# A change to a kernel

A Trainium2 kernel in raw Bass. Each change is traced through the code before it is run; then its result is given, and at the end why.

## The inputs

From the reference program:

~~~python
D_MODEL = 1024
BATCH = 1
SEQ = 256
DEPTH = 2
N_A = DEPTH // 2
N_B = DEPTH - N_A
N_DENSE = (DEPTH + 1) // 2
N_MOE = DEPTH // 2
GLA_HEADS = 4
GLA_DK = D_MODEL // 2 // GLA_HEADS
GLA_DV = D_MODEL // GLA_HEADS
GLA_QK = GLA_HEADS * GLA_DK
GLA_V = GLA_HEADS * GLA_DV
GLA_GATE_RANK = 16
GLA_GATE_NORM = 16.0
GLA_CHUNK = 64
GLA_IN = 2 * GLA_QK + GLA_V + GLA_GATE_RANK + GLA_V
SB_HEADS = 8
SB_HEAD_DIM = D_MODEL // SB_HEADS
SB_BLOCK = 128
FFN_DIM = 2816
N_EXPERTS = 8
TOP_K = 2
EXPERT_DIM = 3584
RMS_EPS = 1e-6
HEAD_DIM = 64
A_HEADS = 16
A_WIDTH = A_HEADS * HEAD_DIM
DILATED_PAIRS = ((128, 1), (512, 4), (2048, 16))
B_HEADS = D_MODEL // (2 * HEAD_DIM)
B_QK_WIDTH = 2 * B_HEADS * HEAD_DIM
B_V_DIM = 2 * HEAD_DIM
B_WIDTH = B_HEADS * B_V_DIM
IN_WIDTHS = (A_WIDTH, A_WIDTH, A_WIDTH, A_WIDTH,
             B_QK_WIDTH, B_QK_WIDTH, B_WIDTH, B_WIDTH,
             D_MODEL, D_MODEL)
IN_TOTAL = sum(IN_WIDTHS)
ROPE_THETA = 500000.0
ROPE_DIM = HEAD_DIM // 4
def setup_inputs(seed=0):
    out = dict(first_inputs(seed))
    for name, value in second_inputs(seed + 1).items():
        if name != "x":
            out[name + "_2"] = value
    return out
def setup_inputs(seed=0):
    import zlib
    import numpy as np
    out = dict(_drawn_inputs(seed))
    spreads = {}
    factors = {'norm_w_2': 3.996, 'lambda_k1_2': 3.127, 'subln_w_2': 8.0}
    for name, (base, spread) in spreads.items():
        noise = np.random.default_rng([zlib.crc32(name.encode()), seed]).standard_normal(out[name].shape)
        drawn = base * np.exp(spread * noise) if base else spread * noise
        out[name] = jnp.asarray(drawn.astype(out[name].dtype))
    for name, factor in factors.items():
        out[name] = (out[name] * factor).astype(out[name].dtype)
    return out
~~~

## The kernel

This version passes the check below. Parts that the changes do not touch are left out, as marked.

~~~python
import math
from contextlib import ExitStack, nullcontext
import concourse.bass as bass
from concourse import mybir
F32 = mybir.dt.float32
F32R = mybir.dt.float32r
I32 = mybir.dt.int32
ALU = mybir.AluOpType
ACT = mybir.ActivationFunctionType
AX = mybir.AxisListType.X
P = 128
D = 1024
S = 256
TT = S // P
KC = D // P
EPS = 1e-6
SUB_EPS = 1e-5
GLA_H, GLA_DK, GLA_DV, GLA_C, GLA_RANK = 4, 128, 256, 64, 16
# ... lines 19 to 24 left out
N_PAIRS = N_EXPERTS // 2
# ... lines 26 to 29 left out
A_H, A_HD = 16, 64
B_H, B_HD = 8, 64
NEG = -1e30
SLOT = 4 * 512
SPLIT = 3
# ... lines 35 to 38 left out
G_ATTN0, G_FFN0, G_KV, G_ATTN1, G_FFN1, G_HY0, G_HY1 = (KC * i for i in range(7))
G_BGATE = 7 * KC
G_HEAD = G_BGATE + GLA_H
# ... lines 42 to 51 left out
def room(ctx, nc, name, shape, dt=F32):
    tensor = ctx.enter_context(nc.sbuf_tensor(name, shape, dt))
    rest = -(-(-math.prod(shape[1:]) // 8) * 32) % LINE
    if rest:
        ctx.enter_context(nc.sbuf_tensor(name + "_rest", [P, rest // 4], F32))
    return tensor
class Sem:
    def __init__(self, nc, ctx, name):
        self.sem = ctx.enter_context(nc.semaphore(name))
        self.base = 0
# ... lines 62 to 65 left out
class Sems:
    def __init__(self, K, names):
        self.of = {}
        for n in names:
            shared = names[n] if isinstance(names, dict) else n
            if shared not in K.sems:
                K.sems[shared] = Sem(K.nc, K.ctx, shared)
            self.of[n] = K.sems[shared]
# ... lines 74 to 80 left out
class Stream:
    def __init__(self, nc, ctx, prefix, high, low):
        self.nc, self.ctx, self.prefix, self.high, self.low = nc, ctx, prefix, high, low
        self.rounded = ctx.enter_context(nc.semaphore(prefix + "rounded"))
        self.split = ctx.enter_context(nc.semaphore(prefix + "split"))
        self.rounded_first = ctx.enter_context(nc.semaphore(prefix + "rounded_first"))
        self.split_first = ctx.enter_context(nc.semaphore(prefix + "split_first"))
        self.used = ctx.enter_context(nc.semaphore(prefix + "used"))
        self.landing = {}
        self.landed = {}
        self.last = {}
        self.tiles = []
        self.parts = {}
        self.issued = 0
        self.cursor = {"act": 0, "dve": 0}
        self.taken = 0
        self.slot = 0
        self.first_half = None
# ... lines 99 to 110 left out
        self.last[name] = n
# ... lines 112 to 117 left out
        (dst, src), = self.parts[0][0]
# ... lines 119 to 121 left out
        (dst, src), = self.parts.pop(0)[0]
# ... lines 123 to 133 left out
    def round_tile(self, act, place, memory, landed, value, before, first_half=None):
# ... lines 135 to 161 left out
    def operand(self, place, cols):
        return self.high[:, place, cols], self.low[:, place, cols]
# ... lines 164 to 169 left out
def build(nc, I, out, stop=None, cap=CAP):
    with ExitStack() as ctx:
        K = Core()
        K.nc, K.I, K.ctx, K.cap = nc, I, ctx, cap
        K.block = ctx.enter_context(nc.Block())
        def sb(name, shape, dt=F32):
            return room(ctx, nc, name, shape, dt)
        K.h = sb("h", [P, TT, D])
        K.xT = (sb("xT_high", [P, KC, S], F32R), sb("xT_low", [P, KC, S], F32R))
        K.xn = sb("xn", [P, TT, D])
        K.ring = sb("ring", [P, RING, SLOT])
        high, low = sb("w_high", [P, SPLIT, SLOT], F32R), sb("w_low", [P, SPLIT, SLOT], F32R)
        K.consts = sb("consts_sb", [P, N_CONST])
        K.stat, K.sums, K.sums2 = sb("stat", [P, 4, TT]), sb("sums", [P, 2, TT]), sb("sums_again", [P, 2, TT])
        K.rstd, K.rstd1 = sb("rstd", [P, TT]), sb("rstd_first", [P, TT])
        K.bank = [ctx.enter_context(nc.psum_tensor(f"bank{i}", [P, 512], F32)) for i in range(8)]
        K.W = Stream(nc, ctx, "w_", high, low)
        K.s_x00, K.s_x01, K.s_half, K.s_x1, K.s_ident, K.s_consts, K.s_out = (ctx.enter_context(nc.semaphore(n)) for n in ("x_loaded_00", "x_loaded_01", "first_half_landed", "x_loaded_1", "ident_loaded", "consts_loaded", "out_stored"))
        K.mm, K.evac_act, K.evac_dve = (Sem(nc, ctx, n) for n in ("matmul", "evac_act", "evac_dve"))
        K.norm = {n: Sem(nc, ctx, n) for n in ("sumsq", "var", "std", "rstd", "xT_psum", "xT_high", "xT_low", "rowed", "sumsq2", "chain_norm", "std2",
                                               "h_scaled", "scaled_first", "scaled")}
        K.norm["chain"] = K.norm["chain_norm"]
        K.wr = tuple(sb("route_w_" + n, [P, KC, N_EXPERTS], F32R) for n in ("high", "low"))
        K.s_wr_high, K.s_wr_low = (ctx.enter_context(nc.semaphore("route_w_" + n)) for n in ("rounded", "rest"))
        K.gains_twice = sb("gains_twice", [P, KC])
        K.s_twice = ctx.enter_context(nc.semaphore("gains_twice"))
        K.w_router = sb("w_router", [P, KC, N_EXPERTS])
        K.s_router = ctx.enter_context(nc.semaphore("moe_router_loaded"))
        K.s_rows = ctx.enter_context(nc.semaphore("rows_loaded"))
        K.s_rowed = ctx.enter_context(nc.semaphore("rows_times_norm"))
        K.row_of_norm, K.row_last = sb("row_of_norm", [P, D]), sb("row_last", [P, D])
        K.lam_in = sb("lam_in", [P, 2, 4, B_HD])
        K.sems = {}
# ... lines 203 to 207 left out
        K.hy = K.sems
        K.const = lambda name: K.consts[:, C_AT[name][0]:C_AT[name][0] + C_AT[name][1]]
        K.ident = K.const("ident")
        K.gains = K.const("gains")
        K.slots = [(i, K.ring[:, i, :]) for i in range(RING)]
        before_hybrid = ctx.enter_context(ExitStack())
        wide = room(before_hybrid, nc, "ring_wide", [P, RING_WIDE - RING, SLOT], F32)
        K.slots_wide = K.slots + [(RING + i, wide[:, i, :]) for i in range(RING_WIDE - RING)]
        plan_weights(K)
        load_inputs(K)
        turn = gla(K, start_turn(K))
        with ExitStack() as shared:
            K.sb_u = room(shared, nc, "sb_u", [P, TT, 3 * D], F32)
            K.xq = tuple(room(shared, nc, "sb_xq_" + n, [P, KC, S], F32R) for n in ("high", "low"))
            turn = ffn(K, turn)
            turn = stick_breaking(K, turn)
        turn = moe(K, turn)
        before_hybrid.close()
        turn = hybrid(K, 0, turn)
        hybrid(K, 1, turn)
        store(K, out)
def load_inputs(K):
    with nullcontext(K.block) as block:
# ... lines 231 to 234 left out
        def _(sync):
            x = K.I["x"].rearrange("b (t p) d -> p (b t) d", p=P)
            sync.dma_start(K.h[:, 0, 0:512], x[:, 0, 0:512]).then_inc(K.s_x00, 16)
            K.W.issue_first(sync, K.s_half)
            sync.dma_start(K.h[:, 1, 0:512], x[:, 1, 0:512]).then_inc(K.s_x01, 16)
            K.W.issue_second(sync)
            K.W.issue(sync, 0, 2)
            sync.dma_start(K.h[:, :, 512:D], x[:, :, 512:D]).then_inc(K.s_x1, 16)
            K.W.issue(sync, 0)
            sync.dma_start(K.consts[:, P + N_GAINS:], K.I["consts"][:, P + N_GAINS:]).then_inc(K.s_consts, 16)
def load_rows(K, sync):
    for n, row in (("ffn_norm_1", K.row_of_norm), ("final_norm_w_2", K.row_last)):
        sync.dma_start(row[:], K.I[n].partition_broadcast(P)).then_inc(K.s_rows, 16)
    for layer in range(2):
        for i, n in enumerate(("lambda_q1_2", "lambda_k1_2", "lambda_q2_2", "lambda_k2_2")):
# ... lines 250 to 256 stand in the diff
        with nullcontext(K.block) as block:
            @block.tensor
            def _(pe):
                def work(n):
                    for _ in range(n):
                        K.nc.tensor.matmul(K.bank[3][:, 0:2 * P], warm[:, 0:P], warm[:, P:], start=True, stop=True)
# ... lines 263 to 265 left out
                turn.pe(pe, 0, (0,))
                work(2)
                turn.pe(pe, 0, (1,))
# ... lines 269 to 278 left out
            def _(dve):
                K.nc.vector.memset(warm[:], 1.0).then_inc(s_warm, 1)
                dve.wait_ge(K.s_ident, 16)
                K.nc.vector.tensor_tensor(K.gains_twice[:], K.gains[:, G_LAST:G_LAST + KC], K.gains[:, G_HY0:G_HY0 + KC], ALU.mult).then_inc(K.s_twice, 1)
# ... lines 283 to 286 left out
def store(K, out):
    with nullcontext(K.block) as block:
        @block.sync
        def _(sync):
            dst = out.rearrange("b (t p) d -> p (b t) d", p=P)
# ... lines 292 to 298 left out
def plan_proj(K, name, n, slots, head=False, given=0):
# ... lines 300 to 307 left out
SB_BLOCKS = ((0, 0), (1, D), (3, 512), (4, D + 512), (2, 2 * D), (5, 2 * D + 512))
def plan_weights(K):
    I, wide = K.I, K.slots_wide
    K.t_gla = plan_proj(K, "gla_in_tiles", 6, wide, True)
    K.t_gla_out = plan_proj(K, "gla_out_tiles", 2, wide, True)
    K.t_ffn = {u: K.W.plan(wide, tile_parts(I["ffn_tiles"][i])) for i, u in enumerate(step_order(FFN_STEPS))}
    K.t_sb = [K.W.plan(wide, tile_parts(I["sb_in_tiles"][2 * SB_BLOCKS[j][0] + half])) for j, half in tile_order(6, True)]
    K.t_sb_out = plan_proj(K, "sb_out_tiles", 2, wide, True)
    K.W.slot, K.t_moe = 0, len(K.W.tiles)
    for u in range(RING_WIDE):
        K.W.plan(wide, tile_parts(pair_tile(K, 0, u)))
def wait_all(eng, waits):
    for sem, n in waits:
        eng.wait_ge(sem, n)
def wait_projected_before(K, eng, beside):
# ... lines 323 to 349 stand in the diff
        return self.targets[j][0][:, 4 * n + c:4 * n + c + 1]
    def act(self, act, n, ts=range(TT)):
        K = self.K
        for j, (_, dst) in enumerate(self.targets):
            for t in ts:
                if j:
                    self.wait(act, "xT_low", self.part(n, j - 1, t))
# ... lines 357 to 376 stand in the diff
            act.wait_ge(*self.ready(n, t))
            cols = slice(512 * n, 512 * (n + 1))
            K.nc.scalar.activation(K.xn[:, t, cols] if scratch is None else scratch[t][:], K.h[:, t, cols], ACT.Square, accum_out=K.sums[:, n, t:t + 1]).then_inc(K.norm["sumsq"].sem, 1)
# ... lines 380 to 385 left out
    def total(self, dve):
        self.wait(dve, "sumsq", 4)
        self.K.nc.vector.scalar_tensor_tensor(out=self.K.stat[:, 0, :], in0=self.K.sums[:, 0, :], scalar=EPS * D, in1=self.K.sums[:, 1, :],
                                              op0=ALU.add, op1=ALU.add).then_inc(self.K.norm["var"].sem, 1)
    def root(self, act):
        self.wait(act, "var", 1)
        self.K.nc.scalar.activation(self.K.stat[:, 1, :], self.K.stat[:, 0, :], ACT.Sqrt, scale=1.0 / D).then_inc(self.K.norm["std"].sem, 1)
    def inverse(self, dve):
        self.wait(dve, "std", 1)
        self.K.nc.vector.reciprocal(self.K.rstd[:], self.K.stat[:, 1, :]).then_inc(self.K.norm["rstd"].sem, 1)
class LastNorm(Turn):
    def __init__(self, K, ready, row):
        self.row = row
        Turn.__init__(self, K, [], (), ready)
        for name, n in (("rowed", 3), ("scaled_first", 2), ("scaled", 2)):
            sem = K.norm[name]
            self.base[name] = sem.base
    def times_row(self, dve, n, ts=range(TT)):
        K = self.K
        for t in ts:
            self.wait(dve, "sumsq", 2 * n + t + 1)
            cols = slice(512 * n, 512 * (n + 1))
            K.nc.vector.tensor_tensor(K.h[:, t, cols], K.h[:, t, cols], self.row[:, cols], ALU.mult).then_inc(K.norm["rowed"].sem, 1)
    def total(self, dve):
        self.times_row(dve, 1, (0,))
        Turn.total(self, dve)
    def scale_first(self, act):
        K = self.K
        for n in range(2):
            self.wait(act, "rowed", 2 * n + 1)
            cols = slice(512 * n, 512 * (n + 1))
            K.nc.scalar.activation(K.h[:, 0, cols], K.h[:, 0, cols], ACT.Copy, scale=K.rstd[:, 0:1]).then_inc(K.norm["scaled_first"].sem, 1)
    def scale_second(self, dve):
        K = self.K
        self.wait(dve, "rowed", 2)
        K.nc.vector.tensor_scalar(K.h[:, 1, 0:512], K.h[:, 1, 0:512], K.rstd[:, 1:2], None, ALU.mult).then_inc(K.norm["scaled"].sem, 1)
# ... lines 422 to 429 stand in the diff
            self.base[name] = sem.base
            sem.close(n)
    def times_row(self, dve, n):
        K = self.K
        for t in range(TT):
            self.wait(dve, "xT_psum", 2 * n + t + 1)
            self.wait(dve, "sumsq", 2 * n + t + 1)
            cols = slice(512 * n, 512 * (n + 1))
            K.nc.vector.tensor_tensor(K.h[:, t, cols], K.h[:, t, cols], self.row[:, cols], ALU.mult).then_inc(K.norm["rowed"].sem, 1)
    def squares_again(self, act, n):
        K = self.K
        for t in range(TT):
            self.wait(act, "rowed", 2 * n + t + 1)
            cols = slice(512 * n, 512 * (n + 1))
            K.nc.scalar.activation(K.xn[:, t, cols], K.h[:, t, cols], ACT.Square, accum_out=K.sums2[:, n, t:t + 1]).then_inc(K.norm["sumsq2"].sem, 1)
    def inverse(self, dve):
        K, n = self.K, 0
        def then(ins):
            nonlocal n
            n += 1
            ins.then_inc(K.norm["chain"].sem, 1)
            self.wait(dve, "chain", n)
        self.wait(dve, "std", 1)
# ... lines 453 to 462 left out
        K = self.K
# ... lines 464 to 466 left out
        K.nc.vector.tensor_tensor(K.rstd[:], K.stat[:, 3, :], K.rstd1[:], ALU.mult).then_inc(K.norm["rstd"].sem, 1)
# ... lines 468 to 479 left out
    def late(self, dve):
        K = self.K
        for t in range(TT):
            for n in range(2):
                cols = slice(512 * n, 512 * (n + 1))
                K.nc.vector.tensor_scalar(K.h[:, t, cols], K.h[:, t, cols], K.rstd1[:, t:t + 1], None, ALU.mult).then_inc(K.norm["h_scaled"].sem, 1)
# ... lines 486 to 488 left out
def project(K, blocks, lhs, dst=None, head=None, tail=None, lhs_ready=(), target=lambda j: 0, between=None):
    nc, W = K.nc, K.W
# ... lines 491 to 493 left out
    lhs = lhs if isinstance(lhs, list) else [lhs] * n
    add = dst is None
    if add:
        assert n == 2
        dst = lambda j, t: K.h[:, t, 512 * j:512 * (j + 1)]
    order = tile_order(n, head)
    with nullcontext(K.block) as block:
# ... lines 501 to 504 left out
        def _(pe):
            wait_all(pe, lhs_ready)
            for v, (j, half) in enumerate(order):
                tile = first + v
                for t, evac in enumerate((K.evac_act, K.evac_dve)):
                    if j >= 2 and half == 0:
                        pe.wait_ge(evac.sem, evac.at(j - 1))
# ... lines 512 to 519 stand in the diff
                        last.then_inc(K.mm.sem, 1)
                if head and v == 0:
                    head.pe(pe, 1)
                if tail and (j, half) == (1, 0):
                    tail.pe(pe, 0)
        @block.scalar
        def _(act):
# ... lines 527 to 529 left out
            for v, (j, half) in enumerate(order):
# ... lines 531 to 538 left out
                if half == 1 and not add:
                    act.wait_ge(K.mm.sem, K.mm.at(j + 1))
                    nc.scalar.activation(dst(j, 0), K.bank[(2 * j) % 4][:], ACT.Copy, scale=K.rstd[:, 0:1]).then_inc(K.evac_act.sem, 1)
                W.prepare(act, "act", first + v + 1 + SPLIT)
        @block.vector
        def _(dve):
# ... lines 545 to 547 left out
            for v, (j, half) in enumerate(order):
# ... lines 549 to 559 left out
                if half == 1:
                    if add:
                        dve.wait_ge(K.mm.sem, K.mm.at(j + 1))
                        nc.vector.tensor_tensor(dst(j, 0), K.bank[(2 * j) % 4][:], dst(j, 0), ALU.add).then_inc(K.evac_act.sem, 1)
                    dve.wait_ge(W.used, first + v + 1)
                    b = K.bank[(2 * j + 1) % 4]
                    if add:
                        nc.vector.tensor_tensor(dst(j, 1), b[:], dst(j, 1), ALU.add).then_inc(K.evac_dve.sem, 1)
                    else:
                        nc.vector.tensor_scalar(dst(j, 1), b[:], K.rstd[:, 1:2], None, ALU.mult).then_inc(K.evac_dve.sem, 1)
                W.prepare(dve, "dve", first + v + 1 + SPLIT)
    for s in (K.mm, K.evac_act, K.evac_dve):
        s.close(n)
# ... lines 573 to 580 stand in the diff
        last = matmul3(nc, bank[:], tuple(x[:, kk, t * P:(t + 1) * P] for x in lhs), W.operand(place, slice(k * 512, (k + 1) * 512)),
                       start=(kk == 0), stop=(kk == KC - 1))
    return last
def transposes(nc, K, bank, srcs, width=P):
    for j, src in enumerate(srcs):
        last = nc.tensor.transpose(bank[:, j * width:(j + 1) * width], src, K.ident)
    return last
def gla(K, head):
    nc, W, B = K.nc, K.W, K.bank
    first, first_out = K.t_gla[0], K.t_gla_out[0]
    order = tile_order(6, True)
    assert first == W.taken == 0 and first_out == 12
    W.taken += 16
    with ExitStack() as ctx:
        def sb(name, shape):
            return room(ctx, nc, name, shape, F32)
        def sem(name):
            return K.ctx.enter_context(nc.semaphore(name))
        U = sb("gla_u", [P, TT, 2 * GLA_QK + 2 * GLA_V])
# ... lines 600 to 624 left out
        pair = lambda b: b[:].rearrange("p (h s) -> p h s", h=2)
# ... lines 626 to 630 left out
        tail = Turn(K, [(K.gains[:, G_FFN0:G_FFN0 + KC], K.xT)], ((4, 5), (6, 7)),
                    lambda n, t: ((K.evac_dve.sem, in_dve + 6 + n + 1) if t else (K.evac_act.sem, in_act + 6 + n + 1)))
# ... lines 633 to 640 left out
        def projected(eng, j):
            eng.wait_ge(K.evac_act.sem, in_act + j + 1)
            eng.wait_ge(K.evac_dve.sem, in_dve + j + 1)
        with nullcontext(K.block) as block:
# ... lines 645 to 652 left out
            def _(pe):
                def tile_in(tile, t):
                    j, half = order[tile]
                    if j >= 2 and half == 0:
                        evac, base = ((K.evac_act, in_act), (K.evac_dve, in_dve))[t]
                        pe.wait_ge(evac.sem, base + j - 1)
# ... lines 659 to 666 stand in the diff
                        last.then_inc(K.mm.sem, 1)
                def low_rank():
                    pe.wait_ge(K.s_consts, 16)
                    pe.wait_ge(ev["diag"], ev.at("diag", TT))
# ... lines 671 to 674 left out
                    for c in range(KC):
                        last = matmul3(nc, B[4][0:GLA_RANK, 0:S], tuple(w[:, c, :] for w in w_lr3), tuple(x[:, c, :] for x in K.xT),
                                       start=(c == 0), stop=(c == KC - 1))
# ... lines 678 to 701 left out
                def kv(g, n):
# ... lines 703 to 708 left out
                    t, part = n // 2, slice((n % 2) * GLA_C, (n % 2 + 1) * GLA_C)
# ... lines 710 to 787 left out
            def _(act):
# ... lines 789 to 814 left out
                def y_high(g, t):
                    act.wait_ge(ev["ogT"], ev.at("ogT", out_index(g, t)))
                    act.wait_ge(W.used, 11 + g)
                    for c in range(2):
                        ins = nc.scalar.activation(K.xT[0][:, 4 * g + c:4 * g + 4:2, t * P:(t + 1) * P], quad(B[YT_BANK[g, t]])[:, c:4:2, :], ACT.Copy,
                                                   scale=K.gains[:, G_HEAD + c:G_HEAD + c + 1])
# ... lines 821 to 875 left out
            def _(dve):
# ... lines 877 to 915 left out
                def y_low(g, t):
                    dve.wait_ge(ev["oT_high"], ev.at("oT_high", out_index(g, t)))
                    for c in range(2):
                        part = (slice(None), slice(4 * g + c, 4 * g + 4, 2), slice(t * P, (t + 1) * P))
# ... lines 920 to 1015 left out
def ffn(K, head):
    nc, W, B = K.nc, K.W, K.bank
    N, first = FFN_STEPS, W.taken
    W.taken += 3 * N
    number = K.t_ffn
    with ExitStack() as ctx:
# ... lines 1022 to 1027 left out
        tail = Turn(K, [(K.gains[:, G_KV:G_KV + KC], K.xT), (K.gains[:, G_ATTN1:G_ATTN1 + KC], K.xq)], ((4, 5), (6, 7)),
                    lambda n, t: (f["added"], first_added + 2 * n + t + 1))
        with nullcontext(K.block) as block:
# ... lines 1031 to 1034 left out
            def _(pe):
# ... lines 1036 to 1049 left out
                def turn(c):
# ... lines 1051 to 1157 left out
def stick_breaking(K, head):
    nc, B, W = K.nc, K.bank, K.W
# ... lines 1160 to 1164 left out
    with ExitStack() as ctx:
# ... lines 1166 to 1169 left out
        lhs = [K.xT, xq, K.xT, xq, K.xT, K.xT]
        dst = lambda j, t: U[:, t, SB_BLOCKS[j][1]:SB_BLOCKS[j][1] + 512]
# ... lines 1172 to 1180 left out
        tail = Turn(K, [(K.gains[:, G_FFN1:G_FFN1 + KC], K.xT)], ((4, 5), (6, 7)),
                    lambda n, t: ((K.evac_dve.sem, in_dve + 6 + n + 1) if t else (K.evac_act.sem, in_act + 6 + n + 1)))
# ... lines 1183 to 1189 left out
        with nullcontext(K.block) as block:
# ... lines 1191 to 1194 left out
            def _(pe):
# ... lines 1196 to 1209 left out
                def turn(i):
# ... lines 1211 to 1390 left out
            def _(dve):
# ... lines 1392 to 1487 left out
                nc.vector.tensor_tensor(K.wr[1][:], K.w_router[:], K.wr[0][:].bitcast(F32), ALU.subtract).then_inc(K.s_wr_low, 1)
# ... lines 1489 to 1499 left out
        e.close(turned=8, q_out=4, k_out=4, score=8, ln=4, exp=4, values=4, weights=4, oT_high=4, out=3)
    return tail
def next_tile(K, u):
    j, half = tile_order(20, True)[u]
# ... lines 1504 to 1506 left out
class ExpertSems:
    def __init__(self, nc, ctx, prefix, stream, first, value, scattered_before):
        (self.sel, self.gath, self.xh, self.xg, self.silu, self.hid, self.tp, self.hh, self.hT, self.ya, self.yv, self.gps,
         self.gst, self.sc, self.add, self.half) = (
            ctx.enter_context(nc.semaphore(prefix + n)) for n in
            ("chosen", "gathered", "x_rounded", "x", "silu", "hidden", "hiddenT_psum", "hiddenT_rounded", "hiddenT", "y_act",
             "y_dve", "gateT_psum", "gateT", "scattered", "added", "y_half"))
# ... lines 1514 to 1520 stand in the diff
    STEPS = 2 * N
    order = step_order(STEPS)
    PER = len(order)
    number = {u: i for i, u in enumerate(order)}
    assert PER % MOE_RING == 0 and PER % SPLIT == 0
    with ExitStack() as ctx:
# ... lines 1527 to 1531 left out
        W.slot = RING_WIDE
# ... lines 1533 to 1558 left out
        G = ExpertSems(nc, K.ctx, "moe_", W, first, lambda u, n: (W.landing[run0[u][1]], n * per_slot[run0[u][1]] + run0[u][2]), lambda n, q: n or q)
        slot_numbers = K.const("slots")
        first_sel = K.sems["roped"]
        def make_sel(dve, G, pair, slot_numbers, first=False):
# ... lines 1563 to 1569 left out
        def gather(pe, G, n, turned, by_rows=False):
            if by_rows:
                def part(g, odd, t):
                    for i in range(2):
                        last = nc.tensor.matmul(B[GATHERED[g]][:, odd * 2 * P:(odd + 1) * 2 * P], rows[i][:, t, (2 * g + odd) * P:(2 * g + odd + 1) * P],
                                                sel[:, t, :], start=((i, t) == (0, 0)), stop=((i, t) == (1, 1)))
                    return last
# ... lines 1577 to 1599 left out
        def gathered_act(act, G, n):
            for g, b in enumerate(GATHERED):
                act.wait_ge(G.gath, 4 * n + g + 1)
                nc.scalar.activation(pair_of(xg[0], g), B[b][:], ACT.Copy).then_inc(G.xh, 1)
# ... lines 1604 to 1614 left out
        def scattered(dve, G, m):
            for i, (b, t, half) in enumerate(SCATTERED):
                dve.wait_ge(G.sc, 4 * m + i + 1)
                hv = K.h[:, t, half * 512:(half + 1) * 512]
                nc.vector.tensor_tensor(hv, B[b][:], hv, ALU.add).then_inc(G.add, 1)
# ... lines 1620 to 1628 left out
        def pe_run(pe, G, n, pair, first_step, late):
# ... lines 1630 to 1644 left out
            def turn(s):
# ... lines 1646 to 1690 left out
        def act_run(act, G, n, last_tile, late):
            def used(kind, s):
                return n * PER + (G.first + number[kind, s] + 1)
            def split(u):
                if u + SPLIT < last_tile:
                    round_tile(act, G, n, u + SPLIT)
            def turned(s):
                act.wait_ge(G.tp, n * STEPS + s + 1)
                if s >= 2:
                    act.wait_ge(G.stream.used, used("dn", s - 2))
                nc.scalar.activation(hT[0][:, s % 2, :], turn_bank(s), ACT.Copy).then_inc(G.hh, 1)
            def finished(q):
                act.wait_ge(G.half, n * 2 + q + 1)
                if G.scattered_before(n, q):
                    act.wait_ge(G.sc, n * 8 + 4 * q)
                act.wait_ge(G.silu, n * STEPS + q * N + 4)
                nc.scalar.activation(y[0][:, 0:512], B[0][:], ACT.Copy, scale=slot_gate[:]).then_inc(G.ya, 1)
                act.wait_ge(G.stream.used, used("dn", q * N + N - 1))
                nc.scalar.activation(y[0][:, 512:], B[1][:], ACT.Copy, scale=slot_gate[:]).then_inc(G.ya, 1)
            for s in range(STEPS):
                if s == N + 1:
                    finished(0)
                if s:
                    turned(s - 1)
                if s % N == 3:
                    act.wait_ge(G.gst, n * 2 + s // N + 1)
                    nc.scalar.activation(summed[:], B[7][:, 0:S], ACT.Copy, accum_out=slot_gate[:])
                split(number["guA", s])
                act.wait_ge(G.stream.used, used("guB", s))
                if s >= 2:
                    act.wait_ge(G.hid, n * STEPS + s - 1)
                nc.scalar.activation(sg[:, s % 2, :], B[4 + s % 2][:, 0:FC], ACT.Silu).then_inc(G.silu, 1)
                if s == STEPS - 1 and late is None:
                    turned(s)
                split(number["guB", s])
                if s == STEPS - 1 and late is not None:
                    late()
                    turned(s)
                if s:
                    split(number["dn", s - 1])
            finished(1)
            split(number["dn", STEPS - 1])
        def dve_run(dve, G, n, pair, last_tile, first_step, third_step, late):
            def split(u):
                if u + SPLIT < last_tile:
                    rest_of_tile(dve, G, n, u + SPLIT)
            def turned(s):
                dve.wait_ge(G.hh, n * STEPS + s + 1)
                nc.vector.tensor_tensor(hT[1][:, s % 2, :], turn_bank(s), hT[0][:, s % 2, :].bitcast(F32), ALU.subtract).then_inc(G.hT, 1)
# ... lines 1740 to 1749 left out
            for s in range(STEPS):
# ... lines 1751 to 1765 left out
                if s == STEPS - 1 and late is None:
                    turned(s)
                split(number["guB", s])
                if s == STEPS - 1 and late is not None:
                    late()
                    turned(s)
                if s:
                    split(number["dn", s - 1])
                if s % N == 2:
                    dve.wait_ge(G.gps, n * 2 + s // N + 1)
                    nc.vector.tensor_scalar(selT[:], B[7][:, 0:S], 0.0, None, ALU.is_gt).then_inc(G.gst, 1)
                if s == N + 2:
# ... lines 1778 to 1784 stand in the diff
            @block.sync
            def _(sync):
                def load(pair, u, src):
                    sync.wait_ge(W.split, pair * PER + (first + u - MOE_RING + 1))
                    sync.dma_start(run0[u][0], src).then_inc(W.landing[run0[u][1]], 16)
                W.issue(sync, first + PER)
                overflows["SP"] = overflowing(K, sync, table)
                sync.wait_ge(K.s_xn, TT)
                sync.dma_start(K.row_of_norm[:], K.I["final_norm"].partition_broadcast(P)).then_inc(K.s_rows, 16)
                for pair in range(1, PAIRS):
                    for u in range(PER):
                        load(pair, u, pair_tile(K, pair, u))
                for u in range(SPLIT):
                    load(PAIRS, u, next_tile(K, u))
            @block.tensor
            def _(pe):
                gather(pe, G, 0, None, True)
                overflows["PE"] = overflowing(K, pe, table)
                for pair in range(PAIRS):
                    pe_run(pe, G, pair, pair, lambda: scatter(pe, G, pair * 2 - 1) if pair else None, (lambda: gather(pe, G, pair + 1, pair * STEPS + STEPS - 1)) if pair < PAIRS - 1 else None)
                scatter(pe, G, E - 1)
                tail.pe(pe, 0)
            @block.scalar
            def _(act):
                W.prepare(act, "act", first + 1)
                gathered_act(act, G, 0)
# ... lines 1811 to 1817 stand in the diff
            def _(dve):
                W.prepare(dve, "dve", first + 1)
                gathered_dve(dve, G, 0)
                overflows["DVE"] = overflowing(K, dve, table)
# ... lines 1822 to 1828 stand in the diff
                dve.wait_ge(K.s_rows, 176)
                dve.wait_ge(K.s_twice, 1)
                tail.dve(dve, 0)
        first_sel.close(1)
        for name, n in per_slot.items():
            W.landed[name] += n * (PAIRS - 1)
        for u in order[:SPLIT]:
            W.landed[run0[number[u]][1]] += 16
        W.taken = len(W.tiles) + PER * (PAIRS - 1)
        W.tiles += [None] * (PER * (PAIRS - 1) + 1)
# ... lines 1839 to 1845 stand in the diff
                     gather, gathered_act, gathered_dve, scatter, scattered, round_tile, rest_of_tile, pe_run, act_run, dve_run)
    return tail
def overflowing(K, eng, table):
    eng.wait_ge(K.s_table, 1)
    return eng.value_load(table[0:1, 2 * N_PAIRS:2 * N_PAIRS + 1], min_val=0, max_val=3)
def moe_overflow(K, tail, overflows, table, order, number, slots, run0, make_sel, gather, gathered_act, gathered_dve, scatter, scattered,
                 round_tile, rest_of_tile, pe_run, act_run, dve_run):
    nc, PAIRS, PER = K.nc, N_PAIRS, len(order)
# ... lines 1854 to 1862 left out
    again_landed, again_high, again_low = (K.ctx.enter_context(nc.semaphore("over_again_" + n)) for n in ("landed", "rounded", "split"))
    G = ExpertSems(nc, K.ctx, "over_", F, 0, lambda u, n: (F.landing[run0[u][1]], n * per_slot[run0[u][1]] + landed[u]), lambda n, q: q)
    def each(eng, some, body, after):
        with eng.If(some > 0):
            with eng.Fori(0, PAIRS) as pair:
                more = eng.value_load(table[0:1, bass.ds(pair, 1)], min_val=0, max_val=1)
                n = eng.value_load(table[0:1, bass.ds(pair + PAIRS, 1)], min_val=0, max_val=3)
                with eng.If(more > 0):
                    body(pair, n)
            after()
    with nullcontext(K.block) as block:
# ... lines 1874 to 1880 stand in the diff
                    if u >= MOE_RING:
                        sync.wait_ge(F.split, n * PER + (u - MOE_RING + 1))
                    sync.dma_start(run0[u][0], pair_tile(K, pair, u)).then_inc(F.landing[run0[u][1]], 16)
                sync.wait_ge(finished, n + 1)
                sync.sem_inc(left, 1)
            def after():
                for u in range(SPLIT):
                    sync.dma_start(run0[u][0], next_tile(K, u)).then_inc(again_landed, 16)
# ... lines 1889 to 1891 left out
        def _(pe):
            def body(pair, n):
                gather(pe, G, n, None)
                pe_run(pe, G, n, pair, lambda: None, None)
                scatter(pe, G, n * 2 + 1)
                pe.wait_ge(finished, n + 1)
# ... lines 1898 to 1904 stand in the diff
        def _(act):
            def body(pair, n):
                for u in range(SPLIT):
                    F.round_tile(act, u, run0[u][0], *G.value(u, n), None)
                gathered_act(act, G, n)
                act_run(act, G, n, PER, None)
                act.wait_ge(finished, n + 1)
                act.sem_inc(left, 1)
            def after():
                act.wait_ge(again_landed, 16 * SPLIT)
                for u in range(SPLIT):
                    nc.scalar.activation(F.high[:, (K.W.taken + u) % SPLIT, :], run0[u][0], ACT.Copy).then_inc(again_high, 1)
# ... lines 1917 to 1923 stand in the diff
        @block.vector
        def _(dve):
            def body(pair, n):
# ... lines 1927 to 1930 left out
                dve_run(dve, G, n, pair, PER, lambda: None, lambda: None, None)
                scattered(dve, G, n * 2 + 1)
                dve.wait_ge(G.add, n * 8 + 8)
                dve.sem_inc(finished, 1)
            def after():
                for u in range(SPLIT):
                    dve.wait_ge(again_high, u + 1)
                    nc.vector.tensor_tensor(F.low[:, (K.W.taken + u) % SPLIT, :], run0[u][0], F.high[:, (K.W.taken + u) % SPLIT, :].bitcast(F32), ALU.subtract).then_inc(again_low, 1)
# ... lines 1939 to 1945 stand in the diff
            each(dve, overflows["DVE"], body, after)
def route(K, posm, gate, table, rows, head, choose):
    nc, B, E = K.nc, K.bank, N_EXPERTS
# ... lines 1949 to 1961 left out
        s_mm, s_ch, s_d, s_ex, s_high, s_xn, v, K.s_table = (K.ctx.enter_context(nc.semaphore("route_" + n)) for n in
                                         ("matmuls", "chosen", "shifted", "exp", "rows_high", "rows", "chain", "table"))
        K.s_xn = s_xn
# ... lines 1965 to 2089 left out
    K.t_before_a, K.t_beside_a, K.t_beside_b = blocks[:a], blocks[a:b], blocks[b:]
    for n in range(12):
        K.W.plan(K.slots, tile_parts(K.I[f"hy{layer}_tiles"][40 + n]))
class Beside:
    def __init__(self, K, blocks, dst, banks, lhs=None, unscaled=()):
        self.K, self.first, self.n, self.dst, self.banks, self.unscaled = K, K.W.taken, len(blocks), dst, banks, unscaled
        self.lhs = lhs or [K.xT] * self.n
        assert blocks[0] == self.first
        K.W.taken += 2 * self.n
        self.act_before, self.dve_before = K.evac_act.base, K.evac_dve.base
    def pe(self, pe, v):
        K, W, j, half = self.K, self.K.W, v // 2, v % 2
# ... lines 2102 to 2109 left out
    def act(self, act, v):
        K, j = self.K, v // 2
        if v % 2:
            act.wait_ge(K.mm.sem, K.mm.at(j + 1))
            K.nc.scalar.activation(self.dst(j, 0), self.banks[0][:], ACT.Copy,
                                   scale=1.0 if j in self.unscaled else K.rstd[:, 0:1]).then_inc(K.evac_act.sem, 1)
        K.W.prepare(act, "act", self.first + v + 1 + SPLIT)
    def dve(self, dve, v):
        K, j = self.K, v // 2
# ... lines 2119 to 2127 left out
        for sem in (self.K.mm, self.K.evac_act, self.K.evac_dve):
# ... lines 2129 to 2139 left out
def hybrid(K, layer, head):
    nc, B, W = K.nc, K.bank, K.W
# ... lines 2142 to 2147 left out
        K.W.slot = 0
# ... lines 2149 to 2160 left out
    with ExitStack() as ctx:
# ... lines 2162 to 2164 left out
        U = sb("u", [P, TT, 6 * D], ctx=ctx)
# ... lines 2166 to 2180 left out
        E = K.hy
# ... lines 2182 to 2187 left out
        def wait(eng, name, n):
            eng.wait_ge(E[name].sem, E[name].at(n))
# ... lines 2190 to 2218 left out
        project(K, K.t_before_a, K.xT, section(BEFORE_A), head=head, between=rope_a)
# ... lines 2220 to 2230 left out
        with nullcontext(K.block) as block:
# ... lines 2232 to 2235 left out
            def _(pe):
# ... lines 2237 to 2249 left out
                def turn(h):
# ... lines 2251 to 2253 left out
                    transposes(nc, K, B[1], [pc[:, h % 2, i * P:(i + 1) * P] for i in range(3)]).then_inc(E["turned"].sem, 1)
                def values(h):
# ... lines 2256 to 2260 left out
                    bank = B[2 + h // 4 % 2]
# ... lines 2262 to 2297 left out
            def _(act):
                def exp(h):
                    for t, cols in PARTS:
                        wait(act, "masked", 2 * h + t + 1)
                        nc.scalar.activation(sc[:, h % 2, 0, cols], sc[:, h % 2, 0, cols], ACT.Exp, bias=nm[:, h % 2, 0, t:t + 1],
                                             scale=-1.0, accum_out=den[:, t, h:h + 1]).then_inc(E["exp"].sem, 1)
# ... lines 2304 to 2328 left out
            def _(dve):
# ... lines 2330 to 2333 left out
                def mask(h):
# ... lines 2335 to 2337 left out
                    for t, cols in PARTS:
                        nc.vector.tensor_tensor_reduce(out=sc[:, h % 2, 0, cols], in0=B[SCORE_BANK[h % 2]][:, cols], in1=K.const("dilneg")[:, cols],
                                                       scale=-(A_HD ** -0.5), scalar=3e38, op0=ALU.add, op1=ALU.min,
# ... lines 2341 to 2415 left out
        with nullcontext(K.block) as block:
# ... lines 2417 to 2420 left out
            def _(pe):
# ... lines 2422 to 2426 left out
                def turn(h):
# ... lines 2428 to 2459 left out
            def _(act):
                def exp(h):
                    for m in range(2):
                        for t, cols in PARTS:
                            wait(act, "masked", 4 * h + 2 * m + t + 1)
                            nc.scalar.activation(sc[:, h % 2, m, cols], sc[:, h % 2, m, cols], ACT.Exp, bias=nm[:, h % 2, m, t:t + 1],
                                                 scale=-1.0, accum_out=den2[:, h % 2, m, t:t + 1]).then_inc(E["exp"].sem, 1)
# ... lines 2467 to 2809 left out
~~~

## The check

Each version is built for the chip and then run in the instruction-level simulator with its race detector on. The run must end, and the outputs must be finite and agree with the reference within bounds. A version can fail by a data race, a semaphore race, a deadlock, NaN or inf, wrong values, a read of memory that it has not written, or a refusal by the build. The simulator fills memory that was never written with NaN and refuses most reads of bytes that still belong to an earlier tile.

## Change 1, to the kernel above

~~~diff
--- before.py
+++ after.py
@@ -250,7 +250,7 @@
             sync.dma_start(K.lam_in[:, layer, i, :], K.I[n][layer:layer + 1, :].partition_broadcast(P)).then_inc(K.s_rows, 16)
     sync.dma_start(K.w_router[:], K.I["moe_w_router"][0].rearrange("(k p) n -> p k n", p=P)).then_inc(K.s_router, 16)
 def start_turn(K):
-    turn = Turn(K, [(K.gains[:, G_ATTN0:G_ATTN0 + KC], K.xT)], ((4, 5), (6, 7)), lambda n, t: (K.s_x1 if n else (K.s_x00, K.s_x01)[t], 16))
+    turn = Turn(K, [(K.gains[:, G_ATTN0:G_ATTN0 + KC], K.xT)], ((4, 5), (6, 7)), lambda n, t: (K.s_x1 if n else (K.s_x00, K.s_x01)[t], 16), (6, 7))
     with ExitStack() as ctx:
         warm = room(ctx, K.nc, "warm", [P, 3 * P], F32)
         s_warm = K.ctx.enter_context(K.nc.semaphore("warm_filled"))
@@ -323,27 +323,33 @@
     eng.wait_ge(K.evac_act.sem, beside.act_before)
     eng.wait_ge(K.evac_dve.sem, beside.dve_before)
 class Turn:
-    def __init__(self, K, targets, banks, ready):
+    def __init__(self, K, targets, banks, ready, second=None):
         self.K, self.targets, self.banks, self.ready, self.nt = K, targets, banks, ready, len(targets)
+        self.second = second
         self.base = {}
-        for name, n in (("sumsq", 4), ("var", 1), ("std", 1), ("rstd", 1), ("xT_psum", 4), ("xT_high", 4 * self.nt), ("xT_low", 4 * self.nt)):
+        for name, n in (("sumsq", 4), ("var", 1), ("std", 1), ("rstd", 1), ("xT_psum", 4), ("xT_high", 8 * self.nt), ("xT_low", 8 * self.nt)):
             sem = K.norm[name]
             self.base[name] = sem.base
             sem.close(n)
     def wait(self, eng, name, n):
         eng.wait_ge(self.K.norm[name].sem, self.base[name] + n)
-    def part(self, n, j, t):
-        return 2 * self.nt * n + 2 * j + t + 1
-    def operand(self, eng, n, t, j=0):
-        self.wait(eng, "xT_low", self.part(n, j, t))
+    def part(self, n, j, t, pair=1):
+        return 2 * (2 * self.nt * n + 2 * j + t) + pair + 1
+    def operand(self, eng, n, t, j=0, pair=1):
+        self.wait(eng, "xT_low", self.part(n, j, t, pair))
+    def bank(self, n, t, c):
+        return self.K.bank[self.second[t] if self.second and n == 0 and c >= 2 else self.banks[n][t]]
+    def ends(self, n, c):
+        return 1 if self.second and n == 0 and c % 2 else 2 if c == 3 else 0
     def scaled(self, eng):
         self.wait(eng, "rstd", 1)
     def pe(self, pe, n, ts=range(TT)):
         K = self.K
         for t in ts:
             pe.wait_ge(*self.ready(n, t))
-            transposes(K.nc, K, K.bank[self.banks[n][t]], [K.h[:, t, (4 * n + c) * P:(4 * n + c + 1) * P] for c in range(4)]).then_inc(
-                K.norm["xT_psum"].sem, 1)
+            for c in range(4):
+                last = K.nc.tensor.transpose(self.bank(n, t, c)[:, c * P:(c + 1) * P], K.h[:, t, (4 * n + c) * P:(4 * n + c + 1) * P], K.ident)
+            last.then_inc(K.norm["xT_psum"].sem, 1)
     def piece(self, x, n, t, c):
         return x[:, 4 * n + c, t * P:(t + 1) * P]
     def gain(self, j, n, c):
@@ -357,20 +363,23 @@
                 else:
                     self.wait(act, "xT_psum", 2 * n + t + 1)
                 for c in range(4):
-                    last = K.nc.scalar.activation(self.piece(dst[0], n, t, c), K.bank[self.banks[n][t]][:, c * P:(c + 1) * P], ACT.Copy,
-                                                  scale=self.gain(j, n, c))
-                last.then_inc(K.norm["xT_high"].sem, 1)
+                    ins = K.nc.scalar.activation(self.piece(dst[0], n, t, c), self.bank(n, t, c)[:, c * P:(c + 1) * P], ACT.Copy,
+                                                 scale=self.gain(j, n, c))
+                    if self.ends(n, c):
+                        ins.then_inc(K.norm["xT_high"].sem, self.ends(n, c))
     def dve(self, dve, n, ts=range(TT), js=None):
         K = self.K
         for j in range(len(self.targets)) if js is None else js:
             dst = self.targets[j][1]
             for t in ts:
-                self.wait(dve, "xT_high", self.part(n, j, t))
                 for c in range(4):
-                    last = K.nc.vector.scalar_tensor_tensor(out=self.piece(dst[1], n, t, c), in0=K.bank[self.banks[n][t]][:, c * P:(c + 1) * P],
-                                                            scalar=self.gain(j, n, c), in1=self.piece(dst[0], n, t, c).bitcast(F32),
-                                                            op0=ALU.mult, op1=ALU.subtract)
-                last.then_inc(K.norm["xT_low"].sem, 1)
+                    if c % 2 == 0:
+                        self.wait(dve, "xT_high", self.part(n, j, t, c // 2 if self.second and n == 0 else 1))
+                    ins = K.nc.vector.scalar_tensor_tensor(out=self.piece(dst[1], n, t, c), in0=self.bank(n, t, c)[:, c * P:(c + 1) * P],
+                                                           scalar=self.gain(j, n, c), in1=self.piece(dst[0], n, t, c).bitcast(F32),
+                                                           op0=ALU.mult, op1=ALU.subtract)
+                    if self.ends(n, c):
+                        ins.then_inc(K.norm["xT_low"].sem, self.ends(n, c))
     def squares(self, act, n, scratch=None):
         K = self.K
         for t in range(TT):
@@ -422,8 +431,8 @@
         K.nc.vector.scalar_tensor_tensor(out=K.h[:, 1, 512:D], in0=K.h[:, 1, 512:D], scalar=K.rstd[:, 1:2], in1=self.row[:, 512:D],
                                          op0=ALU.mult, op1=ALU.mult).then_inc(K.norm["scaled"].sem, 1)
 class TurnTwice(Turn):
-    def __init__(self, K, targets, banks, ready, row):
-        Turn.__init__(self, K, targets, banks, ready)
+    def __init__(self, K, targets, banks, ready, row, second):
+        Turn.__init__(self, K, targets, banks, ready, second)
         self.row, self.two = row, {}
         for name, n in (("rowed", 4), ("sumsq2", 4), ("chain", 6), ("std2", 1), ("h_scaled", 4)):
             sem = K.norm[name]
@@ -512,8 +521,10 @@
                     if head and j < 2:
                         if half == 0 and (j, t) != (0, 0):
                             pe.wait_ge(*head.ready(1, j))
-                        head.operand(pe, half, t, target(j))
-                    last = block_half(nc, K.bank[(2 * j + t) % 4], lhs[j], W, tile % SPLIT, t, half, pe, tile + 1)
+                        turned = lambda pair: head.operand(pe, half, t, target(j), pair)
+                    else:
+                        turned = None
+                    last = block_half(nc, K.bank[(2 * j + t) % 4], lhs[j], W, tile % SPLIT, t, half, pe, tile + 1, turned)
                     if t == 1:
                         last.then_inc(W.used, 1)
                     elif half == 1:
@@ -573,8 +584,10 @@
 def added(K):
     base = (K.evac_act.base, K.evac_dve.base)
     return lambda n, t: ((K.evac_dve if t else K.evac_act).sem, base[t] + n + 1)
-def block_half(nc, bank, lhs, W, place, t, half, pe, number):
+def block_half(nc, bank, lhs, W, place, t, half, pe, number, turned=None):
     for k in range(4):
+        if turned and k % 2 == 0:
+            turned(k // 2)
         if t == 0 and k % 2 == 0:
             pe.wait_ge(W.split if k else W.split_first, number)
         kk = 4 * half + k
@@ -659,8 +672,8 @@
                     if j < 2:
                         if half == 0 and (j, t) != (0, 0):
                             pe.wait_ge(*head.ready(1, j))
-                        head.operand(pe, half, t)
-                    last = block_half(nc, B[(2 * j + t) % 4], K.xT, W, tile % SPLIT, t, half, pe, tile + 1)
+                    last = block_half(nc, B[(2 * j + t) % 4], K.xT, W, tile % SPLIT, t, half, pe, tile + 1,
+                                      (lambda pair: head.operand(pe, half, t, 0, pair)) if j < 2 else None)
                     if t == 1:
                         last.then_inc(W.used, 1)
                     elif half == 1:
@@ -1514,7 +1527,7 @@
         self.stream, self.first = stream, first
         self.value = value
         self.scattered_before = scattered_before
-SCATTERED = ((2, 0, 0), (7, 1, 0), (3, 0, 1), (6, 1, 1))
+SCATTERED = ((6, 0, 0), (7, 1, 0), (2, 0, 1), (3, 1, 1))
 def moe(K, head):
     nc, W, B = K.nc, K.W, K.bank
     E, N, PAIRS = N_EXPERTS, MOE_STEPS, N_PAIRS
@@ -1778,7 +1791,7 @@
                     third_step()
             finished(1)
             split(number["dn", STEPS - 1])
-        tail = TurnTwice(K, [(K.gains_twice, K.xT)], ((4, 5), (6, 7)), lambda n, t: (G.add, 4 * (E - 1) + 2 * n + t + 1), K.row_of_norm)
+        tail = TurnTwice(K, [(K.gains_twice, K.xT)], ((4, 5), (6, 7)), lambda n, t: (G.add, 4 * (E - 1) + 2 * n + t + 1), K.row_of_norm, (6, 7))
         overflows = {}
         W.taken += PER
         with nullcontext(K.block) as block:
@@ -1811,7 +1824,7 @@
                 overflows["ACT"] = overflowing(K, act, table)
                 W.prepare(act, "act", first + SPLIT)
                 for pair in range(PAIRS):
-                    act_run(act, G, pair, *((PER + SPLIT, lambda: gathered_act(act, G, pair + 1)) if pair < PAIRS - 1 else (PER + 1, None)))
+                    act_run(act, G, pair, *((PER + SPLIT, lambda: gathered_act(act, G, pair + 1)) if pair < PAIRS - 1 else (PER + 2, None)))
                 act.wait_ge(K.s_twice, 1)
                 tail.act(act, 0)
             @block.vector
@@ -1822,7 +1835,7 @@
                 W.prepare(dve, "dve", first + SPLIT)
                 for pair in range(PAIRS):
                     more = pair < PAIRS - 1
-                    dve_run(dve, G, pair, pair, PER + (SPLIT if more else 1), lambda: scattered(dve, G, pair * 2 - 1) if pair else None,
+                    dve_run(dve, G, pair, pair, PER + (SPLIT if more else 2), lambda: scattered(dve, G, pair * 2 - 1) if pair else None,
                             (lambda: make_sel(dve, G, pair + 1, slot_numbers[:, 0:P])) if more else lambda: None,
                             (lambda: gathered_dve(dve, G, pair + 1)) if more else None)
                 scattered(dve, G, E - 1)
@@ -1839,7 +1852,7 @@
         for u in range(1, SPLIT):
             W.tiles.append((run0[u][0], run0[u][1], W.landed[run0[u][1]]))
         W.issued = len(W.tiles)
-        W.cursor["act"] = W.cursor["dve"] = W.taken + 1
+        W.cursor["act"] = W.cursor["dve"] = W.taken + 2
         for u in range(SPLIT):
             W.last[run0[u][1]] = W.taken + u
         moe_overflow(K, tail, overflows, table, order, number, slots, run0, lambda dve, G, pair: make_sel(dve, G, pair, slot_numbers[:, P:2 * P]),
@@ -1874,7 +1887,7 @@
         @block.sync
         def _(sync):
             def body(pair, n):
-                sync.wait_ge(K.W.split, K.W.taken + 1)
+                sync.wait_ge(K.W.split, K.W.taken + 2)
                 for memory, name, value in K.W.tiles[K.W.taken + 1:]:
                     sync.wait_ge(K.W.landing[name], value)
                 for u, (kind, c) in enumerate(order):
@@ -1898,7 +1911,9 @@
             def after():
                 pe.wait_ge(again_low, SPLIT)
                 for t in range(TT):
-                    transposes(nc, K, K.bank[tail.banks[0][t]], [K.h[:, t, c * P:(c + 1) * P] for c in range(4)]).then_inc(again_landed, 1)
+                    for c in range(4):
+                        last = nc.tensor.transpose(tail.bank(0, t, c)[:, c * P:(c + 1) * P], K.h[:, t, c * P:(c + 1) * P], K.ident)
+                    last.then_inc(again_landed, 1)
                 pe.wait_ge(again_low, SPLIT + TT)
             each(pe, overflows["PE"], body, after)
         @block.scalar
@@ -1917,7 +1932,7 @@
                 for t in range(TT):
                     act.wait_ge(again_landed, 16 * SPLIT + t + 1)
                     for c in range(4):
-                        last = nc.scalar.activation(tail.piece(K.xT[0], 0, t, c), K.bank[tail.banks[0][t]][:, c * P:(c + 1) * P], ACT.Copy,
+                        last = nc.scalar.activation(tail.piece(K.xT[0], 0, t, c), tail.bank(0, t, c)[:, c * P:(c + 1) * P], ACT.Copy,
                                                     scale=tail.gain(0, 0, c))
                     last.then_inc(again_high, 1)
             each(act, overflows["ACT"], body, after)
@@ -1939,7 +1954,7 @@
                 for t in range(TT):
                     dve.wait_ge(again_high, SPLIT + t + 1)
                     for c in range(4):
-                        last = nc.vector.scalar_tensor_tensor(out=tail.piece(K.xT[1], 0, t, c), in0=K.bank[tail.banks[0][t]][:, c * P:(c + 1) * P],
+                        last = nc.vector.scalar_tensor_tensor(out=tail.piece(K.xT[1], 0, t, c), in0=tail.bank(0, t, c)[:, c * P:(c + 1) * P],
                                                               scalar=tail.gain(0, 0, c), in1=tail.piece(K.xT[0], 0, t, c).bitcast(F32),
                                                               op0=ALU.mult, op1=ALU.subtract)
                     last.then_inc(again_low, 1)
~~~

### Trace

1. The hunks in order.
 - `start_turn`: passes second banks (6, 7).
 - `Turn`: doubles the counts of `xT_high`/`xT_low` to 8·nt, and adds `part(..., pair)`, `bank()` and `ends()`. `pe`, `act` and `dve` now work on column pairs.
 - `TurnTwice`: takes `second`.
 - `project`, `block_half`, gla: `head.operand` moves inside the k loop, one wait per pair.
 - `SCATTERED`: banks 2,7,3,6 become 6,7,2,3.
 - moe `tail`: gets (6, 7).
 - Last pair of `act_run`/`dve_run`: PER+1 becomes PER+2; the cursor becomes taken+2.
 - Overflow: sync waits split taken+2; the repeated transposes use `tail.bank`.

2. Counts. `ends` with `second` and n=0: c=0→0, c=1→1, c=2→0, c=3→1, total 2. For n=1, or with no `second`, c=3 gives 2. So each (n,j,t) adds 2, and 2·2·nt·2 = 8·nt, which is what `close` registers. `part` with pair=1 is 2·(index+1). With nt=1: (0,t0) 1,2; (0,t1) 3,4; (1,t0) 5,6; (1,t1) 7,8. For nt=2 the index is 4n+2j+t, the order in which `dve` loops j then t. `LastNorm` has nt=0 and closes 0. The counts agree.

3. Can an odd wait pass early where the increment is 2? For n=1, t=0, pair 0 the wait is 5. The value stands at 4 until `ins.then_inc(..., 2)` at c=3 makes it 6. That pass comes only after all four columns. One engine increments each semaphore, so no two increments compete for a wait.

4. Is an increment of 2 from ScalarE or VectorE legal? The printed passing code uses 1 on compute instructions. The Trainium skill's overview says that compute semaphores increment by 1 and DMA ones by 16; it does not say that a builder check refuses 2. This stays a residual doubt.

5. Start turn, n=0. PE writes t=0: c=0,1 to bank 4, c=2,3 to bank 6; the last transpose increments `xT_psum`. By the Trainium skill's TensorE page, MATMULs, of which a transpose is one, complete in program order, so one increment covers four. ScalarE reads bank 4 and increments `xT_high` to 1. VectorE waits `part(0,0,0,0)` = 1 and reads bank 4 while ScalarE reads bank 6. VectorE's c=2 waits for 2, after ScalarE has finished bank 6. For t=1 the banks are 5 and 7, with waits 3 and 4. While PE writes 5 and 7, the readers hold 4 and 6. No bank is shared at one time.

6. Can `pe(1)` overwrite banks 6 and 7 while n=0 columns are being read? `pe(1)` itself waits only for `ready(1,t)`. In `project`, `if head and v == 0: head.pe(pe, 1)` stands after the t loop of tile 0. There `block_half` called `turned(0)` and `turned(1)` for t=0 and t=1, that is `xT_low` ≥ 1,2,3,4. The value 4 means that VectorE has read bank 7, which ScalarE had finished before. That closes the hybrid use. In gla the place of `head.pe(pe, 1)` lies in left-out lines; the printed waits inside tile 0 are the same.

7. The moved waits. In `block_half` `turned(k // 2)` precedes the matmul on kk = 4·half+k: k=0 waits pair 0 (columns 0,1), k=2 waits pair 1 (columns 2,3). The lambdas read half, t, j during the call, before the loop changes them. For j ≥ 2, `None` is passed; the first two blocks have already waited for everything.

8. moe `tail`. `ready(0,0)` is add 4·(E−1)+1, increment i=0, now bank 6 with (t0, half 0). Hence bank 6 has been read by `scattered` before the transposes of t=0 write it. `ready(0,1)` is i=1, bank 7. The remaining additions read banks 2 and 3, which the tail does not write. The old table would have left bank 6 for i=3; the new order closes this. The pair (t, half) at each i is unchanged, so `2*n + t + 1` still names the right piece of h.

9. Banks 2 and 3 are now read last. `project` writes them at j=1. Before (j,t)=(1,0) at half 0, PE waits `head.ready(1,1)`, the fourth add. So both banks are free. Bank 0 at (0,0) has no such wait, but SCATTERED never uses it.

10. Could the new order harm scatters inside `pe_run`? Its turns, `scatter` and `GATHERED` are left out. A wait for all four adds would cover any order; a wait by bank position might not: bank 3 moved from third to fourth, bank 2 from first to third. The printed `finished` wait `n * 8 + 4 * q` counts whole scatters. Nothing printed shows a bank-indexed wait, so this cannot be decided further.

11. The extra tile. In `act_run` the final splits are guB, then dn of the step before, then dn of the last. Reading the order from those calls, they carry numbers PER−3, PER−2 and PER−1, giving u+SPLIT = PER, PER+1, PER+2. The bound PER+2 admits PER and PER+1. The data: sync runs `load(PAIRS, u, next_tile(K, u))` for u=0..2, so tile 1 is loaded. `G.value` for a later pair adds whole `per_slot` counts, and `round_tile` already serves PER..PER+2 for earlier pairs.

12. Deadlock through that tile? Its place is that of tile PER−2, the dn of the step before. Rounding it waits, in left-out lines, for a use by PE. That dn needs hT of step L−1, and `turned(s - 1)` ran at the start of this iteration. `turned(L)` runs before the guB split when `late` is None. On VectorE `split(dn)` follows its own `turned(s)`. No engine waits on something behind itself in the printed lines.

13. Bookkeeping. `W.tiles` has length taken+1 before the append loop, so taken+1 and taken+2 are appended. The cursor taken+2 skips taken and taken+1, exactly the two prepared. A cursor left at taken+1 would have repeated one; both engines move alike.

14. Overflow. F's rounding of tile 0 may reuse a place whose high part VectorE still reads for taken+1. F's tile must land first, and sync issues it only after `wait_ge(K.W.split, K.W.taken + 2)`. That covers both tiles, and `after` rebuilds all SPLIT places. The repeated transposes read h and write banks 4,6 then 5,7. ScalarE waits per t, VectorE per `again_high`. Can the body's PE writes meet tail reads of 6 and 7? Every piece of the body gather uses `sel`, made by VectorE after `tail.dve`; the wait itself is left out.

15. Other waits on `xT_low`/`xT_high`. Those printed go through `part` or `operand`, default pair=1: `act` with j−1 and ffn-style `operand` stay full waits. A literal count in a left-out line would now pass early, but none is printed.

16. Weighing. No fault follows from printed lines. The riskiest new access is the moe tail's write into banks 6 and 7. `ready` on the first two adds with the reordered `SCATTERED` closes it, and tile 0's `xT_low` waits close the later reuse. Residual risk is an increment of 2 and unseen bank waits in the expert loop. The forecast is that the version passes.

Verdict before the run: it passes the check (chance of passing: 77 in 100).

### Result

The version passed the check.

## Why change 1 passed

A near version failed with a data race:

~~~text
PsumBankConflict: PSUM bank conflict (core 0): PE WRITE(bank0) and the earlier Activation READ(bank0) both use PSUM bank 0, partitions 0-31, and nothing orders them: the earlier instruction is Activation instruction #1280 and engine PE is only synchronized with Activation instructions through #1278.
Prior Instruction I-12322 : ACT Activation out=[dt.float32r@xT_high_set+768:[[2048, 128], [1, 128]]] in=[dt.float32@bank0_set+384:[[512, 128], [1, 128]], 0, dt.float32@gains_twice_set+3:[[8, 128], [1, 1]], 0] func=ActivationFunctionType.Copy  update:S[xT_high]++1
[cut]
~~~

From that version to this one:

~~~diff
--- before.py
+++ after.py
@@ -1528,5 +1528,5 @@
         self.value = value
         self.scattered_before = scattered_before
-SCATTERED = ((2, 0, 0), (7, 1, 0), (3, 0, 1), (6, 1, 1))
+SCATTERED = ((6, 0, 0), (7, 1, 0), (2, 0, 1), (3, 1, 1))
 def moe(K, head):
     nc, W, B = K.nc, K.W, K.bank
@@ -1792,5 +1792,5 @@
             finished(1)
             split(number["dn", STEPS - 1])
-        tail = TurnTwice(K, [(K.gains_twice, K.xT)], ((4, 5), (6, 7)), lambda n, t: (G.add, 4 * (E - 1) + 2 * n + t + 1), K.row_of_norm, (0, 1))
+        tail = TurnTwice(K, [(K.gains_twice, K.xT)], ((4, 5), (6, 7)), lambda n, t: (G.add, 4 * (E - 1) + 2 * n + t + 1), K.row_of_norm, (6, 7))
         overflows = {}
         W.taken += PER
~~~

The rule, from the PSUM skill page, is that two engines must not touch one PSUM bank and quadrant at once. The checker's message asks for order: it reports two engines' accesses to one bank and quadrant when nothing orders them. The riskiest point is the first tile of `project`: with the new waits, PE starts after `turned(0)`, that is, after columns 0 and 1 only, while ScalarE may still be reading columns 2 and 3 from the `second` bank.

`project` writes `K.bank[(2 * j + t) % 4]`, so banks 0 to 3. With `(0, 1)` as `second`, nothing kept the first matmul from writing bank 0 while ScalarE still read it. The message shows this: the read at `bank0_set+384` feeding `xT_high_set+768` is column 3, Activation #1280, and PE is synchronized only through #1278. Counting back, #1278 is column 1.

With `(6, 7)`, `project` does not write those banks. Only `head.pe(pe, 1)` does, after tile 0 has waited for both pairs of both t, up to `xT_low` 4.

Banks 6 and 7 were scatter outputs, so `SCATTERED` had to put them first. `ready(0, 0)` and `ready(0, 1)` now follow the additions that read banks 6 and 7. In the old table bank 6 was read by the fourth addition. That old order with `(6, 7)` is not run.

On a chip. No chip run of this version is shown, and a pass in the simulator leaves that open.

The trace in hindsight. The forecast was right. Steps 6 and 8 decided it: the `xT_low` wait for 4 before `head.pe(pe, 1)`, and the reordered `SCATTERED` behind `ready`. Step 9's remark "Bank 0 at (0,0) has no such wait" is about the additions of `scattered`, not about the tail's own reads. The gap that makes banks 0 and 1 unsuitable lies in the waits of step 7: the first matmul of each t in tile 0 waits only for pair 0. No step asked whether that matmul writes the bank from which columns 2 and 3 are still read.

Steps 10, 12 and 14 rested on left-out lines (the scatter, the rounding wait, the overflow body's `sel`), and step 11 read the order from the calls. The pass settles the builder's acceptance of an increment of 2 (step 4) and, for the input that was run, steps 10 and 12. The overflow path is settled only if that input overflowed, which is not shown.

To carry over. When a wait is split so that a consumer starts after part of a producer's tile, check that the consumer's own output banks differ from those the rest of the tile is still read from. When a transpose takes over a scatter bank, check that its wait follows the addition that reads that bank.
